# A change to a kernel

A Trainium2 kernel in Tile for eight cores. Each change is traced through the code before it is run; then its result is given, and at the end why.

## The inputs

From the reference program:

~~~python
D_MODEL = 2048
BATCH = 1
SEQ = 256
DEPTH = 1
MIX_WIDTH = D_MODEL
DA_WIDTH = MIX_WIDTH // 2
RW_WIDTH = MIX_WIDTH - DA_WIDTH
DA_HEADS = 8
DA_V_DIM = DA_WIDTH // DA_HEADS
DA_QK_DIM = DA_V_DIM // 2
RW_HEAD_SIZE = 64
RW_HEADS = RW_WIDTH // RW_HEAD_SIZE
RW_DECAY_LORA = 64
RW_A_LORA = 64
RW_GATE_LORA = 160
IN_COLS = 3 * DA_WIDTH + 3 * RW_WIDTH
Q_BLOCK = 128
N_GROUPS = 4
EXPERTS_PER_GROUP = 8
N_EXPERTS = N_GROUPS * EXPERTS_PER_GROUP
TOP_K_IN_GROUP = 2
D_EXPERT = 512
MOE_BLOCK = 128
NORM_EPS = 1e-6
LN_X_EPS = 64e-5
kernel_name = 'hybrid_diffattn_rwkv7_hmoe'
~~~

The reference program's inputs, by name, type and shape, before any split over the cores:

~~~text
x: bfloat16 [1, 256, 2048]
g_mix: bfloat16 [1, 2048]
w_in: bfloat16 [1, 2048, 6144]
w_out: bfloat16 [1, 2048, 2048]
da_lambda_q1: bfloat16 [1, 64]
da_lambda_k1: bfloat16 [1, 64]
da_lambda_q2: bfloat16 [1, 64]
da_lambda_k2: bfloat16 [1, 64]
da_subln_g: bfloat16 [1, 128]
rw_mu_x: bfloat16 [1, 3, 2048]
rw_mu_rkv: bfloat16 [1, 3, 1024]
rw_w0: bfloat16 [1, 1024]
rw_w1: bfloat16 [1, 2048, 64]
rw_w2: bfloat16 [1, 64, 1024]
rw_a0: bfloat16 [1, 1024]
rw_a1: bfloat16 [1, 2048, 64]
rw_a2: bfloat16 [1, 64, 1024]
rw_g1: bfloat16 [1, 2048, 160]
rw_g2: bfloat16 [1, 160, 1024]
rw_k_k: bfloat16 [1, 1024]
rw_k_a: bfloat16 [1, 1024]
rw_r_k: bfloat16 [1, 16, 64]
rw_ln_w: bfloat16 [1, 1024]
rw_ln_b: bfloat16 [1, 1024]
g_ffn: bfloat16 [1, 2048]
moe_w_group: bfloat16 [1, 2048, 4]
moe_b_group: bfloat16 [1, 4]
moe_w_expert: bfloat16 [1, 2048, 32]
moe_b_expert: bfloat16 [1, 4, 8]
moe_w_gate: bfloat16 [1, 32, 2048, 512]
moe_w_up: bfloat16 [1, 32, 2048, 512]
moe_w_down: bfloat16 [1, 32, 512, 2048]
g_final: bfloat16 [2048]
~~~

## The kernel

This version passes the check below. Parts that the changes do not touch are left out, as marked.

~~~python
import math
import numpy as np
import ml_dtypes
from concourse import mybir
import concourse.bass as bass
from concourse.masks import make_identity
BF = mybir.dt.bfloat16
F32 = mybir.dt.float32
F32R = mybir.dt.float32r
ALU = mybir.AluOpType
ACT = mybir.ActivationFunctionType
AX = mybir.AxisListType
GROUP = [list(range(8))]
DEPSYNC = mybir.DependencyInfo(mybir.DependencyClass.Sync, mybir.DependencyReason.DATA)
LAM_INIT = 0.8 - 0.6 * math.exp(0.0)
CH = 64
def input_shard_spec():
    E = ("core_a", "core_b", "hbm")
    return {
        "w_out": (None, None, E),
        "rw_w1": (None, None, E), "rw_a1": (None, None, E), "rw_g1": (None, None, E),
        "rw_w2": (None, None, E), "rw_a2": (None, None, E), "rw_g2": (None, None, E),
        "rw_mu_rkv": (None, None, E),
        "rw_w0": (None, E), "rw_a0": (None, E), "rw_k_k": (None, E), "rw_k_a": (None, E),
        "rw_ln_w": (None, E), "rw_ln_b": (None, E), "rw_r_k": (None, E, None),
        "g_ffn": (None, E), "g_final": (E,),
        "moe_w_group": (None, E, None), "moe_w_expert": (None, E, None),
# ... lines 28 to 30 left out
def _consts():
    p = np.arange(128)[:, None]
    f = np.arange(128)[None, :]
    same = (p // 64) == (f // 64)
# ... lines 35 to 45 left out
    cols += [c1, c2]
    cb = np.concatenate([c.astype(np.float32) for c in cols], axis=1).astype(ml_dtypes.bfloat16)
    al = np.zeros((8, 128, 256), np.float32)
    j = np.arange(256)[None, :]
    for c in range(8):
        d = (128 + np.arange(128)[:, None]) - j
        al[c] = np.where(d >= 0, -(2.0 ** -(c + 1)) * d, -1e30)
    return cb, al
def kernel(tc, ins, outs):
    nc = tc.nc
    V, S, P, T, D = nc.vector, nc.scalar, nc.gpsimd, nc.tensor, nc.sync
# ... lines 57 to 60 left out
    K = 1024
    Q, R1, RING, WK = 0, 32 * K, 84 * K, 148 * K
    class Place:
        def __init__(self, pool, segs):
            self.pool, self.segs, self.named = pool, [list(x) for x in segs], {}
        def tile(self, shape, dt, name, offset=None):
            nb = (int(np.prod(shape[1:])) * (2 if dt == BF else 4) + 31) // 32 * 32
            if offset is None and name in self.named:
                offset = self.named[name]
            if offset is None:
                seg = next(x for x in self.segs if x[0] + nb <= x[1])
                offset = seg[0]
                seg[0] += nb
                self.named[name] = offset
            return self.pool.tile(list(shape), dt, name=name, offset=offset)
    with tc.sbuf_pool(name="keep", bufs=1) as kp, tc.sbuf_pool(name="arena", bufs=1) as ar:
        pA_cm, pD_cm = tc.psum_pool(name="psA", bufs=6), tc.psum_pool(name="psD", bufs=2)
        pools = {"A": pA_cm.__enter__(), "D": pD_cm.__enter__()}
        ep = Place(ar, [])
        wk = Place(ar, [(WK, WK + 38 * K)])
        def ps(shape=(128, 512), dt=F32, w="A"):
            n = int(np.prod(shape[1:]))
            full = pools[w].tile([128, 512 if dt == F32 else 1024], dt, tag="bank", name="bank")
            ap = full[0:shape[0], 0:n]
            if len(shape) == 3:
                ap = ap.rearrange("p (a b) -> p a b", a=shape[1])
            elif len(shape) == 4:
                ap = ap.rearrange("p (a b c) -> p a b c", a=shape[1], b=shape[2])
            return ap
        idb_t = kp.tile([128, 128], BF, name="idb_t")
        idf_t = kp.tile([128, 128], F32, name="idf_t")
        idb, idf = idb_t[:], idf_t[:]
        for t_ in (idb, idf):
            P.memset(t_, 0.0)
            make_identity(nc, t_, nomemset=True)
        xt = ep.tile([128, 2, 2048], BF, name="xt", offset=RING + 32 * K)
        for b in range(2):
            D.dma_start(out=xt[:, b], in_=ins["x"][0, b * 128:(b + 1) * 128, :])
        gm = wk.tile([128, 16], BF, name="gm")
        S.dma_start(out=gm[:], in_=ins["g_mix"][0].rearrange("(p k) -> p k", p=128))
        mux = wk.tile([128, 3, 16], BF, name="mux")
        S.dma_start(out=mux[:], in_=ins["rw_mu_x"][0].rearrange("m (p k) -> p m k", p=128))
        lr = ep.tile([128, 16 * 36], BF, name="lr", offset=RING + 40 * K)
        l_w = lr[:, 0:128].rearrange("p (k c) -> p k c", k=16)
        l_a = lr[:, 128:256].rearrange("p (k c) -> p k c", k=16)
        l_g = lr[:, 256:576].rearrange("p (k c) -> p k c", k=16)
        S.dma_start(out=l_w, in_=ins["rw_w1"][0].rearrange("(p k) c -> p k c", p=128))
        S.dma_start(out=l_a, in_=ins["rw_a1"][0].rearrange("(p k) c -> p k c", p=128))
        S.dma_start(out=l_g, in_=ins["rw_g1"][0].rearrange("(p k) c -> p k c", p=128))
        S.preload_act_table_set("natural_log_exp_and_others")
        WB = RING + 48 * K
        wb = {q: ep.tile([128, 16, 128], BF, name=f"wb{q}", offset={3: R1, 4: R1 + 4 * K, 5: R1 + 8 * K, 0: WB, 1: WB + 4 * K, 2: WB + 8 * K}[q]) for q in (3, 4, 5, 0, 1, 2)}
        win = {q: ep.tile([128, 16, 128], F32R, name=f"win{q}", offset=o) for q, o in ((3, R1 + 28 * K), (4, R1 + 36 * K), (5, R1 + 44 * K), (0, Q + 16 * K), (1, Q + 24 * K))}
        win2_off = R1 + 36 * K
        def load_win(q):
            return D.dma_start(out=wb[q][:], in_=ins["w_in"][0].rearrange("(p k) c -> p k c", p=128)[:, :, bass.ds(pid * 128 + 1024 * q, 128)])
        load_win(3)
        cb = kp.tile([128, cb_np.shape[1]], BF, name="cb")
        D.dma_start(out=cb[:], in_=cb_d[:, :])
        load_win(4)
        load_win(5)
        pr = wk.tile([16, 128], BF, name="pr")
        P.memset(pr[:], 0.0)
        def load_pr():
            P.dma_start(out=pr[0:3, :], in_=ins["rw_mu_rkv"][0])
            for i, n in enumerate(("rw_w0", "rw_a0", "rw_k_k", "rw_k_a", "rw_ln_w", "rw_ln_b")):
                P.dma_start(out=pr[3 + i:4 + i, :], in_=ins[n][0:1, :])
            P.dma_start(out=pr[9:10, :], in_=ins["rw_r_k"][0].rearrange("h n -> (h n)").rearrange("(o n) -> o n", o=1))
        w2w = kp.tile([128, 128], BF, name="w2w")
        w2a = kp.tile([128, 128], BF, name="w2a")
        g2 = kp.tile([128, 2, 128], BF, name="g2")
        V.memset(w2w[:], 0.0)
        V.memset(w2a[:], 0.0)
        V.memset(g2[:], 0.0)
        D.dma_start(out=w2w[0:64, :], in_=ins["rw_w2"][0])
        D.dma_start(out=w2a[64:128, :], in_=ins["rw_a2"][0])
        D.dma_start(out=g2[0:80], in_=ins["rw_g2"][0].rearrange("(p two) c -> p two c", two=2))
        load_win(0)
        m_su = cb[:, 0:128]
        m_si = cb[:, 128:256]
        m_lev = [cb[:, 384 + 128 * i:512 + 128 * i] for i in range(6)]
        m_rank = cb[:, 1152:1280]
        eps_t = kp.tile([128, 6], F32, name="eps_t")
        for i, v in enumerate((1e-6, 64e-5, 0.0, 1.0, -0.5)):
            V.memset(eps_t[:, i:i + 1], v)
        eps6, eps_ln, one_b, mhalf = eps_t[:, 0:1], eps_t[:, 1:2], eps_t[:, 3:4], eps_t[:, 4:5]
        ones_t = kp.tile([128, 128], F32, name="ones_t")
        V.memset(ones_t[:], 1.0)
        ones = ones_t[:]
        onesb_t = kp.tile([128, 128], BF, name="onesb_t")
        V.memset(onesb_t[:], 1.0)
        onesb = onesb_t[:]
        iot_t = kp.tile([128, 64], F32, name="iot_t")
        P.iota(iot_t[:], pattern=[[1, 64]], base=0, channel_multiplier=0, allow_small_or_imprecise_dtypes=True)
        iot = iot_t[:]
        rev_t = kp.tile([128, 8], F32, name="rev_t")
        V.tensor_scalar(rev_t[:], iot[:, 0:8], -1.0, 8.0, op0=ALU.mult, op1=ALU.add)
        rev8 = rev_t[:]
        estk_t = wk.tile([128, 64], F32, name="estk_t")
        rst_t = wk.tile([128, 4, 64], F32, name="rst_t")
# ... lines 161 to 163 left out
        sc = wk.tile([128, 257], F32, name="sc")
        V.memset(sc[:, 0:1], 0.0)
        raws = [wk.tile([128, 257], F32, name=f"raw{i}") for i in range(3)]
        for t_ in raws:
            V.memset(t_[:, 0:1], 0.0)
        zwa = wk.tile([128, 256], F32, name="zwa")
        zg = wk.tile([128, 2, 256], F32, name="zg")
        V.memset(zg[:], 0.0)
        LW = ep.tile([128, 16, 128], F32R, name="LW", offset=R1 + 12 * K)
        zsrc = ep.tile([128, 16, 56], F32, name="zsrc", offset=R1 + 20 * K)
        P.memset(zsrc[:], 0.0)
        P.tensor_copy(LW[:, :, 72:128], zsrc[:])
        for j, (l, o, n) in enumerate(((l_w, 0, 8), (l_a, 8, 8), (l_g, 16, 20))):
            P.tensor_copy(LW[:, :, o:o + n], l)
            P.tensor_tensor(LW[:, :, 36 + o:36 + o + n], l, mux[:, j, :].unsqueeze(2).to_broadcast([128, 16, n]), op=ALU.mult)
        load_pr()
        AZ, RZ, BZ, KZ, VZ, YZ = (wk.tile([128, 4, 2, CH], F32, name=n) for n in ("AZ", "RZ", "BZ", "KZ", "VZ", "YZ"))
        qz = wk.tile([128, 2, 256], F32, name="qz")
        kd = wk.tile([128, 256], F32, name="kd")
        vd = ep.tile([128, 256], F32, name="vd", offset=R1 + 50 * K)
        vt = wk.tile([128, 2, 128], F32, name="vt")
        cfx = wk.tile([128, 3, 128], F32, name="cfx")
        P.tensor_copy(cfx[:, 1:3].rearrange("p a f -> p (a f)"), cb[:, 1280:1536])
        P.tensor_copy(cfx[:, 0], cb[:, 256:384])
        blk1, c1, c2 = cfx[:, 0], cfx[:, 1], cfx[:, 2]
        w2wf, w2af, g2f = (wk.tile(sh, F32, name=n) for n, sh in (("w2wf", [128, 128]), ("w2af", [128, 128]), ("g2f", [128, 2, 128])))
        P.tensor_copy(w2wf[:], w2w[:])
        P.tensor_copy(w2af[:], w2a[:])
        P.tensor_copy(g2f[:], g2[:])
        ENG = mybir.EngineType
        ms = tc.manual_schedule(engines={ENG.PE, ENG.Activation, ENG.DVE, ENG.Pool})
        ms.__enter__()
        gmf = wk.tile([128, 16], F32, name="gmf")
        V.tensor_copy(gmf[:], gm[:])
        XT = ep.tile([128, 16, 256], F32R, name="XT", offset=Q)
        ssx = wk.tile([128, 2], F32, name="ssx")
        junk = ep.tile([128, 2048], BF, name="junk", offset=RING + 44 * K)
        def evac(k, k4):
            kt = k4 * 4 + k
            if k4 % 2:
                S.activation(XT[:, kt, :], pts[k4][:, k, :], ACT.Copy, scale=gmf[:, kt:kt + 1])
            else:
                V.tensor_scalar(XT[:, kt, :], pts[k4][:, k, :], gmf[:, kt:kt + 1], None, op0=ALU.mult)
        ko = [4 * k4 + k for k in range(4) for k4 in range(4)]
        def mm(pp, w, i0, i1):
            for i in range(i0, i1):
                T.matmul(pp, lhsT=w[:, ko[i], :], rhs=XT[:, ko[i], :], start=(i == 0), stop=(i == 15))
        V.tensor_copy(win[3][:, 0:8], wb[3][:, 0:8])
        P.tensor_copy(win[3][:, 8:16], wb[3][:, 8:16])
        S.activation(junk[:], xt[:, 0, :], ACT.Square, accum_out=ssx[:, 0:1])
        pts = [ps((128, 4, 256), BF) for _ in range(4)]
        for b in range(2):
            for k4 in range(4):
                for k in range(4):
                    T.transpose(pts[k4][:, k, b * 128:(b + 1) * 128], xt[:, b, k4 * 4 + k::16], idb)
        for k in range(4):
            for k4 in range(4):
                evac(k, k4)
        S.activation(junk[:], xt[:, 1, :], ACT.Square, accum_out=ssx[:, 1:2])
        S.copy(win[4][:], wb[4][:])
        V.tensor_copy(win[5][:], wb[5][:])
        pr0 = ps((128, 256))
        pl = ps((128, 256))
        mm(pr0, win[3], 0, 16)
        mm(pl, LW, 0, 16)
        lnx = wk.tile([128, 2], F32, name="lnx")
        rsx = wk.tile([128, 2], F32, name="rsx")
        S.activation(lnx[:], ssx[:], ACT.Ln, bias=eps6, scale=1.0 / 2048)
        S.activation(rsx[:], lnx[:], ACT.Exp, scale=-0.5)
        dg = ep.tile([128, 2, 128], F32, name="dg", offset=RING + 60 * K)
        for b in range(2):
            V.tensor_scalar(dg[:, b, :], idf, rsx[:, b:b + 1], None, op0=ALU.mult)
        V.tensor_tensor(estk_t[:], idf[:, 0:64], idf[:, 64:128], op=ALU.add)
        estk = estk_t[:]
        prb = ps((128, 256))
        T.matmul(prb, lhsT=ones, rhs=dg[:].rearrange("p b c -> p (b c)"), start=True, stop=True)
        rbc = kp.tile([128, 256], F32, name="rbc")
        S.copy(rbc[:], prb)
        ppt = ps((128, 16), BF)
        T.transpose(ppt, pr[:], idb[0:16, 0:16])
        prm = kp.tile([128, 16], F32, name="prm")
        V.tensor_copy(prm[:], ppt)
        c_mu = [prm[:, i:i + 1] for i in range(3)]
        c_w0, c_a0 = prm[:, 3:4], prm[:, 4:5]
        c_kk, c_ka, c_lnw, c_lnb, c_rk = (prm[:, i:i + 1] for i in (5, 6, 7, 8, 9))
        omka = kp.tile([128, 1], F32, name="omka")
        V.tensor_scalar(omka[:], c_ka, -1.0, 1.0, op0=ALU.mult, op1=ALU.add)
        pp1 = ps((128, 256))
        V.tensor_tensor(sc[:, 1:257], pl, rbc[:], op=ALU.mult)
        pz = ps((128, 256))
        T.matmul(pz, lhsT=c1, rhs=sc[:, 1:257], start=True, stop=False)
        T.matmul(pz, lhsT=c2, rhs=sc[:, 0:256], start=False, stop=True)
        mm(pp1, win[4], 0, 16)
        zl = wk.tile([128, 256], F32, name="zl")
        ze = ep.tile([128, 256], F32, name="ze", offset=RING + 61 * K)
        V.tensor_scalar(ze[:], pz, -40.0, None, op0=ALU.max)
        V.tensor_scalar(ze[0:32, :], ze[0:32, :], 2.0, None, op0=ALU.mult)
        S.activation(ze[:], ze[:], ACT.Exp, scale=-1.0)
        S.copy(zl[32:64, :], pz[32:64, :])
        S.activation(ze[:], ze[:], ACT.Ln, bias=one_b)
        S.activation(zl[0:32, :], ze[0:32, :], ACT.Exp, scale=-1.0)
        S.activation(zl[64:96, :], ze[64:96, :], ACT.Exp, scale=-1.0)
        zl_done = V.tensor_scalar(zl[0:32, :], zl[0:32, :], 2.0, -1.0, op0=ALU.mult, op1=ALU.add)
        with tc.collective(replica_groups=GROUP, shared_outs=[zwa[:], zg[:]], sems=1) as cc:
            (recv,) = cc.sems
            inc = 0
            for dst, src in ((zwa[0:64, :], zl[0:8, :]), (zwa[64:128, :], zl[32:40, :]),
                             (zg[0:80, 0, :], zl[64:74, :]), (zg[0:80, 1, :], zl[74:84, :])):
                inc += cc.remote_dma_broadcast_einops(dst, src, remote_sem=recv, repeat="R p f -> S (R p) f")
            cc.wait_inc(recv, inc, acquire=[zwa[:], zg[:]])
        for t_ in (BZ, KZ, VZ, AZ, RZ):
            P.memset(t_[:], 0.0)
        P.memset(qz[:], 0.0)
        P.memset(YZ[:], 0.0)
        P.tensor_copy(win[0][:], wb[0][:])
        tc.add_manual_dep(load_win(1).ins, zl_done.ins.name, DEPSYNC, reason="the broadcast first")
        load_win(2)
        pr2 = wk.tile([4, 128], BF, name="pr2")
        V.memset(pr2[:], 0.0)
        D.dma_start(out=pr2[0:1, :], in_=ins["da_subln_g"][0:1, :])
        D.dma_start(out=pr2[1:3, :], in_=ins["g_ffn"][0].rearrange("(a n) -> a n", a=2))
        lamr = wk.tile([1, 4, 64], BF, name="lamr")
        for i, n in enumerate(("da_lambda_q1", "da_lambda_k1", "da_lambda_q2", "da_lambda_k2")):
            D.dma_start(out=lamr[:, i, :], in_=ins[n][0:1, :])
        alib = wk.tile([128, 256], F32, name="alib")
        D.dma_start(out=alib[:], in_=al_d[bass.ds(pid, 1)].rearrange("o p f -> (o p) f"))
        wo = kp.tile([128, 16, 256], BF, name="wo")
        D.dma_start(out=wo[:], in_=ins["w_out"][0].rearrange("(k p) c -> p k c", p=128))
        xs = kp.tile([128, 2, 256], BF, name="xs")
        D.dma_start(out=xs[:], in_=ins["x"][0].rearrange("(b p) c -> p b c", p=128)[:, :, bass.ds(pid * 256, 256)])
        wr = kp.tile([128, 2, 36], BF, name="wr")
        D.dma_start(out=wr[:, :, 0:4], in_=ins["moe_w_group"][0].rearrange("(a p) g -> p a g", p=128))
        D.dma_start(out=wr[:, :, 4:36], in_=ins["moe_w_expert"][0].rearrange("(a p) g -> p a g", p=128))
        grow = kp.tile([1, 512], BF, name="grow")
        D.dma_start(out=grow[:, 0:256], in_=ins["g_ffn"][0:1, :])
        D.dma_start(out=grow[:, 256:512], in_=ins["g_final"].rearrange("(o n) -> o n", o=1))
        brow = kp.tile([1, 36], BF, name="brow")
        D.dma_start(out=brow[:, 0:4], in_=ins["moe_b_group"][0:1, :])
        D.dma_start(out=brow[:, 4:36], in_=ins["moe_b_expert"][0].rearrange("g e -> (g e)").rearrange("(o n) -> o n", o=1))
        wdmas = []
        def load_piece(kind, e, off):
            w = ar.tile([128, 8192], BF, name=f"w{kind}{e}", offset=off)
            w = w.rearrange("p (k c) -> p k c", k=4 if kind == "d" else 16)
            if kind == "d":
                src = ins["moe_w_down"][0, e].rearrange("(k p) c -> p k c", p=128)
                parts = [(w[:, q], src[:, q]) for q in range(4)]
            else:
                src = ins["moe_w_gate" if kind == "g" else "moe_w_up"][0, e].rearrange("(k p) c -> p k c", p=128)
                parts = [(w[:, 4 * q:4 * q + 4], src[:, 4 * q:4 * q + 4]) for q in range(4)]
            for o, i in parts:
                dm = D.dma_start(out=o, in_=i)
                if len(wdmas) >= 2:
                    tc.add_manual_dep(dm.ins, wdmas[-2].ins.name, DEPSYNC, reason="pace")
# ... lines 317 to 320 left out
        for pr_ in range(2):
            for e in (2 * pr_, 2 * pr_ + 1):
                order += [("g", e), ("u", e)]
            order += [("d", 2 * pr_), ("d", 2 * pr_ + 1)]
        slots = [RING + 16 * K * i for i in range(4)] + [Q, Q + 16 * K, R1 + 36 * K, WK] + [RING + 16 * K * i for i in range(4)]
        def load_next(n):
            for _ in range(n):
                i = len(wseq)
                load_piece(*order[i], slots[i])
        load_next(3)
        def shifted(i, pp):
            raw = raws[i]
            V.tensor_tensor(raw[:, 1:257], pp, rbc[:], op=ALU.mult)
            df = wk.tile([128, 256], F32, name="df")
            V.tensor_tensor(df[:], raw[:, 0:256], raw[:, 1:257], op=ALU.subtract)
            o = wk.tile([128, 256], F32, name=f"rkv{i}")
            V.scalar_tensor_tensor(o[:], df[:], c_mu[i], raw[:, 1:257], op0=ALU.mult, op1=ALU.add)
            return o
        r_ = shifted(0, pr0)
        k_ = shifted(1, pp1)
        pp2 = ps((128, 256))
        mm(pp2, win[5], 0, 3)
        win[2] = ep.tile([128, 16, 128], F32R, name="win2", offset=win2_off)
        P.tensor_copy(win[1][:], wb[1][:])
        S.copy(win[2][:], wb[2][:])
        load_next(1)
        moff = [R1]
        m2off = [R1 + 22 * K]
        def wt(name, shape=(128, 256), dt=F32, at=None):
            nb = int(np.prod(shape[1:])) * (2 if dt == BF else 4)
            nb = (nb + 31) // 32 * 32
            o = moff[0] if at is None else at
            if at is None:
                moff[0] += nb
            return ep.tile(list(shape), dt, name=name, offset=o)
        def wt2(name, shape=(128, 256), dt=F32):
            nb = (int(np.prod(shape[1:])) * (2 if dt == BF else 4) + 31) // 32 * 32
            m2off[0] += nb
            return ep.tile(list(shape), dt, name=name, offset=m2off[0] - nb)
        da = {}
        def da_steps():
            for q in range(3):
                pq = ps((128, 256), w="D")
                for i in range(4):
                    mm(pq, win[q], 4 * i, 4 * i + 4)
                    yield
                if q == 0:
                    for j in range(2):
                        V.tensor_tensor(qz[64 * j:64 * j + 64, j, :], pq[64 * j:64 * j + 64, :], rbc[64 * j:64 * j + 64, :], op=ALU.mult)
                else:
                    V.tensor_tensor((kd if q == 1 else vd)[:], pq, rbc[:], op=ALU.mult)
            lam4 = wk.tile([1, 2, 64], F32, name="lam4")
            V.tensor_tensor(lam4[:], lamr[:, 0::2, :], lamr[:, 1::2, :], op=ALU.mult)
            lams = wk.tile([1, 2], F32, name="lams")
            V.tensor_reduce(lams[:], lam4[:], axis=AX.X, op=ALU.add)
            S.activation(lams[:], lams[:], ACT.Exp)
            lamn = wk.tile([1, 1], F32, name="lamn")
            V.tensor_tensor(lamn[:], lams[:, 1:2], lams[:, 0:1], op=ALU.subtract)
            V.tensor_scalar(lamn[:], lamn[:], -LAM_INIT, None, op0=ALU.add)
            ppt2 = ps((128, 4), BF, w="D")
            T.transpose(ppt2, pr2[:], idb[0:4, 0:4])
            prm2 = kp.tile([128, 4], F32, name="prm2")
            V.tensor_copy(prm2[:], ppt2)
            da["prm2"] = prm2
            plm = ps((128, 1), w="D")
            T.matmul(plm, lhsT=ones[0:1, :], rhs=lamn[:], start=True, stop=True)
            nlam = wk.tile([128, 1], F32, name="nlam")
            V.tensor_copy(nlam[:], plm)
            csub = wk.tile([128, 1], F32, name="csub")
            V.tensor_scalar(csub[:], prm2[:, 0:1], 1.0 - LAM_INIT, None, op0=ALU.mult)
            pvt = ps((128, 2, 128), w="D")
            for b in range(2):
                T.transpose(pvt[:, b], vd[:, b * 128:(b + 1) * 128], idf)
            S.copy(vt[:], pvt)
            yield
            aT = wt("aT", (128, 2, 256), at=da_off + 6144)
            smt = [wt(f"sm{qb}", (128, 2, 256), at=da_off + 2048 + 2048 * qb) for qb in range(2)]
            for qb in (1, 0):
                nk = 128 * (qb + 1)
                sm = smt[qb]
                mx = wk.tile([128, 2], F32, name=f"mx{qb}")
                zz = wk.tile([128, 2], F32, name=f"zz{qb}")
                for j in range(2):
                    psc = ps((128, 256), w="D")
                    T.matmul(psc[:, 0:nk], lhsT=qz[:, j, qb * 128:(qb + 1) * 128], rhs=kd[:, 0:nk], start=True, stop=True)
                    V.scalar_tensor_tensor(sm[:, j, 0:nk], psc[:, 0:nk], 0.125, alib[:, 256 - nk:256], op0=ALU.mult, op1=ALU.add)
                V.tensor_reduce(mx[:], sm[:, :, 0:nk], axis=AX.X, op=ALU.max, negate=True)
# ... lines 408 to 414 left out
            for qb in (1, 0):
                for kb in range(qb + 1):
                    pt = ps((128, 128), w="D")
                    T.transpose(pt, smt[qb][:, 0, kb * 128:(kb + 1) * 128], idf)
                    S.copy(aT[:, kb, qb * 128:(qb + 1) * 128], pt)
                yield
            po = ps((128, 256), w="D")
# ... lines 422 to 424 left out
            oda, osq = wt("oda", at=da_off + 8192), wt("osq", at=da_off + 9216)
            S.copy(oda[:], po)
            V.tensor_tensor(osq[:], oda[:], oda[:], op=ALU.mult)
            yield
            pos = ps((128, 256), w="D")
# ... lines 430 to 433 left out
            odh = wk.tile([128, 2, 256], BF, name="odh")
            S.copy(odh[:, 0], oda[:])
            V.tensor_tensor(odh[:, 1], oda[:], odh[:, 0], op=ALU.subtract)
            da["odh"] = odh
            yield
        steps = da_steps()
        def fill(n):
            for _ in range(n):
                next(steps, None)
        kk, sq, rn = wt("kk"), wt("sq"), wt("rn")
        S.activation(sq[:], k_[:], ACT.Square, scale=c_kk)
        mm(pp2, win[5], 3, 10)
        pss = ps((128, 256))
        T.matmul(pss, lhsT=blk1, rhs=sq[:], start=True, stop=True)
# ... lines 448 to 450 left out
        V.scalar_tensor_tensor(kk[:], k_[:], c_kk, rn[:], op0=ALU.mult, op1=ALU.mult)
        mm(pp2, win[5], 10, 16)
        fill(2)
        pwa = ps((128, 2, 256))
        T.matmul(pwa[:, 0], lhsT=w2wf[:], rhs=zwa[:], start=True, stop=True)
        T.matmul(pwa[:, 1], lhsT=w2af[:], rhs=zwa[:], start=True, stop=True)
        da_off = moff[0]
        sg2 = wt("sg2", (128, 2, 256))
# ... lines 459 to 476 left out
        def c4(ap):
            return ap.rearrange("p (c s) -> p c s", c=4)
        def f2(ap):
            return ap.rearrange("p h s -> p (h s)")
        hsl = [slice(0, 64), slice(64, 128)]
        AR = wt("AR", (128, 4, 2, CH))
        V.tensor_tensor(AR[:, :, 0], c4(kke[:]), c4(ecl[:]), op=ALU.mult)
        for h, sl in enumerate(hsl):
            V.tensor_tensor(BZ[sl, :, h, :], c4(bv[sl, :]), c4(encl[sl, :]), op=ALU.mult)
        V.tensor_tensor(AR[:, :, 1], c4(r_[:]), c4(ecl[:]), op=ALU.mult)
        for h, sl in enumerate(hsl):
            P.tensor_tensor(KZ[sl, :, h, :], c4(k2[sl, :]), c4(encl[sl, :]), op=ALU.mult)
        v_ = shifted(2, pp2)
        fill(10)
        load_next(2)
        RBT, AKT, RKT = wt("RBT", (128, 4, 128)), wt("AKT", (128, 4, 128)), wt("RKT", (128, 4, 128))
        pB, pK = ps((128, 4, 2, 64)), ps((128, 4, 2, 64))
        def products(zt, pp):
            for c in range(4):
                T.matmul(pp[:, c].rearrange("p a t -> p (a t)"), lhsT=f2(zt[:, c]), rhs=AR[:, c].rearrange("p a t -> p (a t)"), start=True, stop=True)
        products(BZ, pB)
        def expand(eng, dst, src, mask, cs=slice(0, 4)):
            n = cs.stop - cs.start
            return eng.tensor_tensor(dst.rearrange("p c (h t) -> p c h t", h=2), src[:, cs].unsqueeze(2).to_broadcast([128, n, 2, 64]),
                                     mask.rearrange("p (h t) -> p h t", h=2).unsqueeze(1).to_broadcast([128, n, 2, 64]), op=ALU.mult)
        lev_off = moff[0]
        NTc = wt("NTc", (128, 4, 64))
        ntl = [wt(f"ntl{i}", (128, 4, 128), F32R if i else F32) for i in range(6)]
        expand(V, ntl[0][:], pB[:, :, 0], m_lev[0])
        S.copy(NTc[:], pB[:, :, 0])
        expand(V, ntl[1][:], pB[:, :, 0], m_lev[1])
        DG = wt("DG", (128, 4, 128), at=da_off)
        for i in range(2, 6):
            expand(P, ntl[i][:], NTc, m_lev[i])
        for c in range(4):
            P.tensor_scalar(DG[:, c], idf, ecl[:, 64 * c + 63:64 * c + 64], None, op0=ALU.mult)
        fill(1)
        products(KZ, pK)
        for h, sl in enumerate(hsl):
            S.copy(VZ[sl, :, h, :], c4(v_[sl, :]))
            S.copy(AZ[sl, :, h, :], AR[sl, :, 0])
            S.copy(RZ[sl, :, h, :], AR[sl, :, 1])
        idbc = idb.unsqueeze(1).to_broadcast([128, 2, 128])
        st = []
        for hf in range(2):
            cs = slice(2 * hf, 2 * hf + 2)
            TT = wt(f"TT0_{hf}", (128, 2, 128), F32R)
            V.tensor_tensor(TT[:], ntl[0][:, cs], idbc, op=ALU.add)
# ... lines 525 to 527 left out
            TM = wt(f"TM0_{hf}", (128, 2, 128), F32R)
            V.tensor_tensor(TM[:], pt, idbc, op=ALU.add)
            st.append([TT, TM])
        WW = [wt(f"WW{hf}", (128, 2, 128), F32R) for hf in range(2)]
        TTn = [wt(f"TT1_{hf}", (128, 2, 128), F32R) for hf in range(2)]
        TMn = [wt(f"TM1_{hf}", (128, 2, 128), F32R) for hf in range(2)]
        TTL = wt("TTL", (128, 4, 128), at=R1 + 14 * K)
        BT, KT = wt("BT", (128, 4, 128)), wt("KT", (128, 4, 128))
        XX, Vt = wt("XX", (128, 4, 192)), wt("Vt", (128, 4, 64), at=R1 + 2 * K)
        def side_dve(i):
            if i < 4:
                pp, a, dst = ((pK, 0, AKT), (pB, 1, RBT), (pK, 1, RKT))[i - 1]
                expand(V, dst[:], pp[:, :, a], m_si if a else m_su)
        def side(i):
            if i == 1:
                pvt = ps((128, 4, 64))
                for c in range(4):
                    T.matmul(pvt[:, c], lhsT=f2(VZ[:, c]), rhs=estk, start=True, stop=True)
                S.copy(Vt[:], pvt)
            elif i in (2, 3, 4):
                src, dst = ((AZ, XX[:, :, 64:192]), (BZ, BT[:]), (KZ, KT[:]))[i - 2]
                pt = ps((128, 4, 128))
                for c in range(4):
                    if src is AZ:
                        T.transpose(pt[:, c], f2(src[:, c]), idf)
                    else:
                        T.matmul(pt[:, c], lhsT=f2(src[:, c]), rhs=DG[:, c], start=True, stop=True)
                S.copy(dst, pt)
            if i == 2:
                pak = ps((128, 4, 64))
                for c in range(4):
                    T.matmul(pak[:, c], lhsT=AKT[:, c], rhs=Vt[:, c], start=True, stop=True)
                S.copy(XX[:, :, 0:64], pak)
        for i in range(1, 6):
            last = i == 5
            for hf in range(2):
# ... lines 564 to 566 left out
                V.tensor_tensor(WW[hf][:], pwm, idbc, op=ALU.add)
            fill(1)
            side_dve(i)
            for hf in range(2):
                TT, TM = st[hf]
                W = WW[hf]
# ... lines 573 to 575 left out
                if last:
                    (S.copy if hf else V.tensor_copy)(TTL[:, 2 * hf:2 * hf + 2], pt2)
                    continue
                pt1 = ps((128, 2, 128))
                for c in range(2):
                    T.matmul(pt1[:, c], lhsT=TT[:, c], rhs=W[:, c], start=True, stop=True)
                S.copy(TMn[hf][:], pt1)
                (S.copy if hf else V.tensor_copy)(TTn[hf][:], pt2)
                st[hf] = [TTn[hf], TMn[hf]]
                TTn[hf], TMn[hf] = TT, TM
            side(i)
            fill(1)
        CG, AH, Bc = wt2("CG", (128, 4, 192)), wt2("AH", (128, 4, 256)), wt2("Bc", (128, 4, 64))
        m2off[0] = R1 + 35 * K
        for c in range(4):
            pcg = ps((128, 192))
            T.matmul(pcg, lhsT=TTL[:, c], rhs=XX[:, c], start=True, stop=True)
            (V.tensor_copy if c % 2 else S.copy)(CG[:, c], pcg)
        fill(2)
        Sb = wt("Sb", (128, 64), at=R1)
        for c in range(4):
            if c < 3:
                pb = ps((128, 64))
                T.matmul(pb, lhsT=KT[:, c], rhs=Vt[:, c], start=True, stop=False)
                T.matmul(pb, lhsT=BT[:, c], rhs=CG[:, c, 0:64], start=False, stop=True)
                S.copy((Bc[:, c] if c else Sb[:]), pb)
            if c:
                pah = ps((128, 2, 128))
# ... lines 604 to 606 left out
                if c < 3:
                    V.tensor_tensor(AH[:, c, 0:128], pah[:, 0], DG[:, c], op=ALU.add)
                V.tensor_tensor(AH[:, c, 128:256], pah[:, 1], f2(RZ[:, c]), op=ALU.add)
        fill(100)
        OD = ep.tile([128, 8, 2, 256], BF, name="OD", offset=R1 + 5 * K)
        odh = da["odh"]
# ... lines 613 to 623 left out
        def y_first(c):
            py = ps((128, 64), w="A" if c < 2 else "D")
            T.matmul(py, lhsT=RKT[:, c], rhs=Vt[:, c], start=True, stop=False)
            T.matmul(py, lhsT=RBT[:, c], rhs=CG[:, c, 0:64], start=False, stop=(c == 0))
            pys.append(py)
# ... lines 629 to 634 left out
        for c in range(4):
            if c:
                T.matmul(pys[c], lhsT=AH[:, c, 128:256], rhs=Ss[c - 1][:], start=False, stop=True)
            (V.tensor_copy if c % 2 else S.copy)(Yt[:, c], pys[c])
        pbo = ps((128, 256))
        T.matmul(pbo, lhsT=blk1, rhs=bo[:], start=True, stop=True)
        pg = ps((128, 256))
        for q in range(2):
            T.matmul(pg, lhsT=g2f[:, q], rhs=zg[:, q], start=(q == 0), stop=(q == 1))
        S.copy(gt[:], pg)
        mn, vr = wt2("mn", (128, 4)), wt2("vr", (128, 4))
        yc, y2 = wt2("yc", (128, 4, 64)), wt2("y2", (128, 4, 64))
# ... lines 647 to 653 left out
        V.tensor_scalar(bnv[:], bnv[:], c_lnb, None, op0=ALU.add)
        fill(3)
        for h, sl in enumerate(hsl):
            V.tensor_tensor(YZ[sl, :, h, :], yc[sl], vr[sl].unsqueeze(2).to_broadcast([64, 4, 64]), op=ALU.mult)
        pyc = ps((128, 4, 64))
        for c in range(4):
            T.matmul(pyc[:, c], lhsT=f2(YZ[:, c]), rhs=estk, start=True, stop=True)
        orw, orh = wt2("orw"), wt2("orh", (128, 2, 256), BF)
        V.scalar_tensor_tensor(orw[:], pyc.rearrange("p c s -> p (c s)"), c_lnw, bnv[:], op0=ALU.mult, op1=ALU.add)
        V.tensor_tensor(orw[:], orw[:], gt[:], op=ALU.mult)
        S.copy(orh[:, 0], orw[:])
        V.tensor_tensor(orh[:, 1], orw[:], orh[:, 0], op=ALU.subtract)
        OR = wt("OR", (128, 8, 2, 256), BF, at=lev_off)
        with tc.collective(replica_groups=GROUP, shared_outs=[OR[:]], sems=1) as cc:
# ... lines 668 to 670 left out
            cc.wait_inc(recv, inc, acquire=[OR[:]])
        load_next(2)
        ms.__exit__(None, None, None)
        phs = [ps((128, 256), w="D") for b in range(2)]
        for src, i0 in ((OD, 0), (OR, 8)):
            for b in range(2):
                for i in range(8):
                    for hl in range(2):
                        T.matmul(phs[b], lhsT=src[:, i, hl, b * 128:(b + 1) * 128], rhs=wo[:, i0 + i, :],
                                 start=(i0 == 0 and i == 0 and hl == 0), stop=(i0 == 8 and i == 7 and hl == 1))
        hs = kp.tile([128, 2, 256], F32, name="hs")
# ... lines 682 to 686 left out
        pools["A"] = pE_cm.__enter__()
        wk = Place(ar, [(WK + 16 * K, WK + 38 * K), (R1 + 33 * K, R1 + 36 * K)])
        HA_o, XE_o, DN_o, MO_o = R1, R1 + 8 * K, R1 + 8 * K + 8256, R1 + 16 * K + 8256
        def wt(name, shape=(128, 256), dt=F32):
            return wk.tile(list(shape), dt, name=name)
        pgr = ps((128, 512))
        T.matmul(pgr, lhsT=onesb[0:1, :], rhs=grow[:], start=True, stop=True)
        gbc = kp.tile([128, 2, 256], F32, name="gbc")
        S.copy(gbc[:].rearrange("p a f -> p (a f)"), pgr)
        pbr = ps((128, 36))
        T.matmul(pbr, lhsT=onesb[0:1, :], rhs=brow[:], start=True, stop=True)
        bbc = kp.tile([128, 36], F32, name="bbc")
        S.copy(bbc[:], pbr)
        wrf = kp.tile([128, 2, 36], F32, name="wrf")
        for a in range(2):
# ... lines 702 to 706 left out
        hT = wk.tile([128, 2, 256], F32, name="hT")
        S.copy(hT[:], pht.rearrange("p a b c -> p a (b c)"))
        lgs = wk.tile([128, 2, 37], F32, name="lgs")
        plg = ps((128, 2, 36))
# ... lines 711 to 714 left out
        hsq = wk.tile([128, 256], F32, name="hsq")
        for b in range(2):
            S.activation(hsq[:], hs[:, b], ACT.Square, accum_out=lgs[:, b, 36:37])
        hg = wk.tile([128, 2, 256], BF, name="hg")
        P.tensor_tensor(hg[:], hs[:], gbc[:, 0].unsqueeze(1).to_broadcast([128, 2, 256]), op=ALU.mult)
        LG = wk.tile([128, 8, 74], F32, name="LG")
        HA = wk.tile([128, 8, 512], BF, name="HA", offset=HA_o)
# ... lines 722 to 737 left out
        def bc(ap, n):
            return ap.unsqueeze(2).to_broadcast([128, 2, n])
        def first_argmax(x, n, nm):
            m, eq, m2 = wt(f"{nm}m", (128, 2)), wt(f"{nm}e", (128, 2, n)), wt(f"{nm}m2", (128, 2))
            V.tensor_reduce(m[:], x, axis=AX.X, op=ALU.max)
            V.tensor_tensor(eq[:], x, bc(m[:], n), op=ALU.is_equal)
            V.tensor_tensor(eq[:], eq[:], rev8[:, 0:n].unsqueeze(1).to_broadcast([128, 2, n]), op=ALU.mult)
            V.tensor_reduce(m2[:], eq[:], axis=AX.X, op=ALU.max)
            V.tensor_tensor(eq[:], eq[:], bc(m2[:], n), op=ALU.is_equal)
            return m, eq
# ... lines 748 to 792 left out
        Pg = wk.tile([128, 2, 4, 64], BF, name="Pg")
        Pw = wk.tile([128, 2, 4, 64], BF, name="Pw")
# ... lines 795 to 798 left out
        PT_ = wk.tile([128, 2, 256], BF, name="PT_")
        ppw = ps((128, 2, 2, 128), BF)
        for pr_ in range(2):
            for b in range(2):
                T.transpose(ppw[:, pr_, b], Pw[:, b, 2 * pr_:2 * pr_ + 2].rearrange("p e s -> p (e s)"), idb)
        S.copy(PT_[:], ppw.rearrange("p a b c -> p a (b c)"))
        XE = wk.tile([128, 16, 256], BF, name="XE", offset=XE_o)
        for k2_ in range(8):
# ... lines 807 to 813 left out
            else:
                S.copy(XE[:, 2 * k2_:2 * k2_ + 2], px)
        HD = wk.tile([128, 4, 4, 128], BF, name="HD")
        P.memset(HD[:], 0.0)
        DN = wk.tile([128, 2, 2048], BF, name="DN", offset=DN_o)
        sgs = [wk.tile([128, 4, 64], F32, name=f"sg{i}") for i in range(2)]
        load_next(4)
        for pr_ in range(2):
            for e in (2 * pr_, 2 * pr_ + 1):
# ... lines 823 to 836 left out
            for n in range(4):
                pd = ps((128, 512))
                i = 0
                for e in (2 * pr_, 2 * pr_ + 1):
                    for j in range(4):
                        T.matmul(pd, lhsT=HD[:, e, j, :], rhs=wseq["d", e][:, j, n * 512:(n + 1) * 512], start=(i == 0), stop=(i == 7))
                        i += 1
                (S.copy if n % 2 else V.tensor_copy)(DN[:, pr_, n * 512:(n + 1) * 512], pd)
        MO = wk.tile([128, 8, 2, 256], BF, name="MO", offset=MO_o)
        for n in range(4):
            for b in range(2):
                pm = ps((128, 2, 256))
                for pr_ in range(2):
                    T.matmul(pm.rearrange("p a f -> p (a f)"), lhsT=PT_[:, pr_, b * 128:(b + 1) * 128], rhs=DN[:, pr_, n * 512:(n + 1) * 512], start=(pr_ == 0), stop=(pr_ == 1))
                (S.copy if b else V.tensor_copy)(MO[:, 2 * n:2 * n + 2, b, :], pm)
        MR = wk.tile([128, 8, 512], BF, name="MR", offset=DN_o)
        with tc.collective(replica_groups=GROUP, shared_outs=[MR[:]], sems=1) as cc:
# ... lines 854 to 859 left out
        yf = wk.tile([128, 2, 256], F32, name="yf")
        V.tensor_tensor(yf[:], pf, hs[:], op=ALU.add)
        fin = wk.tile([128, 260], F32, name="fin")
# ... lines 863 to 865 left out
        FA = wk.tile([128, 8, 258], F32, name="FA", offset=XE_o)
# ... lines 867 to 874 left out
        OUT = wk.tile([128, 2, 8, 256], BF, name="OUT", offset=HA_o)
# ... lines 876 to 884 left out
~~~

## The check

Each version is built for the chip and then run in the instruction-level simulator with its race detector on. The run must end, and the outputs must be finite and agree with the reference within bounds. A version can fail by a data race, a semaphore race, a deadlock, NaN or inf, wrong values, a read of memory that it has not written, or a refusal by the build. The simulator fills memory that was never written with NaN and refuses most reads of bytes that still belong to an earlier tile. Tile gives a tile its slot at its first write; tiles of one tag take their slots in the order in which the code first writes them, while other ready work may be reordered; a deadlock over slots is found when the kernel is built.

## Change 1, to the kernel above

~~~diff
--- before.py
+++ after.py
@@ -122,10 +122,10 @@
         pr = wk.tile([16, 128], BF, name="pr")
         P.memset(pr[:], 0.0)
         def load_pr():
-            P.dma_start(out=pr[0:3, :], in_=ins["rw_mu_rkv"][0])
+            D.dma_start(out=pr[0:3, :], in_=ins["rw_mu_rkv"][0])
             for i, n in enumerate(("rw_w0", "rw_a0", "rw_k_k", "rw_k_a", "rw_ln_w", "rw_ln_b")):
-                P.dma_start(out=pr[3 + i:4 + i, :], in_=ins[n][0:1, :])
-            P.dma_start(out=pr[9:10, :], in_=ins["rw_r_k"][0].rearrange("h n -> (h n)").rearrange("(o n) -> o n", o=1))
+                D.dma_start(out=pr[3 + i:4 + i, :], in_=ins[n][0:1, :])
+            D.dma_start(out=pr[9:10, :], in_=ins["rw_r_k"][0].rearrange("h n -> (h n)").rearrange("(o n) -> o n", o=1))
         w2w = kp.tile([128, 128], BF, name="w2w")
         w2a = kp.tile([128, 128], BF, name="w2a")
         g2 = kp.tile([128, 2, 128], BF, name="g2")
@@ -135,7 +135,7 @@
         D.dma_start(out=w2w[0:64, :], in_=ins["rw_w2"][0])
         D.dma_start(out=w2a[64:128, :], in_=ins["rw_a2"][0])
         D.dma_start(out=g2[0:80], in_=ins["rw_g2"][0].rearrange("(p two) c -> p two c", two=2))
-        load_win(0)
+        load_pr()
         m_su = cb[:, 0:128]
         m_si = cb[:, 128:256]
         m_lev = [cb[:, 384 + 128 * i:512 + 128 * i] for i in range(6)]
@@ -176,20 +176,14 @@
         for j, (l, o, n) in enumerate(((l_w, 0, 8), (l_a, 8, 8), (l_g, 16, 20))):
             P.tensor_copy(LW[:, :, o:o + n], l)
             P.tensor_tensor(LW[:, :, 36 + o:36 + o + n], l, mux[:, j, :].unsqueeze(2).to_broadcast([128, 16, n]), op=ALU.mult)
-        load_pr()
         AZ, RZ, BZ, KZ, VZ, YZ = (wk.tile([128, 4, 2, CH], F32, name=n) for n in ("AZ", "RZ", "BZ", "KZ", "VZ", "YZ"))
         qz = wk.tile([128, 2, 256], F32, name="qz")
         kd = wk.tile([128, 256], F32, name="kd")
         vd = ep.tile([128, 256], F32, name="vd", offset=R1 + 50 * K)
         vt = wk.tile([128, 2, 128], F32, name="vt")
         cfx = wk.tile([128, 3, 128], F32, name="cfx")
-        P.tensor_copy(cfx[:, 1:3].rearrange("p a f -> p (a f)"), cb[:, 1280:1536])
-        P.tensor_copy(cfx[:, 0], cb[:, 256:384])
         blk1, c1, c2 = cfx[:, 0], cfx[:, 1], cfx[:, 2]
         w2wf, w2af, g2f = (wk.tile(sh, F32, name=n) for n, sh in (("w2wf", [128, 128]), ("w2af", [128, 128]), ("g2f", [128, 2, 128])))
-        P.tensor_copy(w2wf[:], w2w[:])
-        P.tensor_copy(w2af[:], w2a[:])
-        P.tensor_copy(g2f[:], g2[:])
         ENG = mybir.EngineType
         ms = tc.manual_schedule(engines={ENG.PE, ENG.Activation, ENG.DVE, ENG.Pool})
         ms.__enter__()
@@ -208,8 +202,7 @@
         def mm(pp, w, i0, i1):
             for i in range(i0, i1):
                 T.matmul(pp, lhsT=w[:, ko[i], :], rhs=XT[:, ko[i], :], start=(i == 0), stop=(i == 15))
-        V.tensor_copy(win[3][:, 0:8], wb[3][:, 0:8])
-        P.tensor_copy(win[3][:, 8:16], wb[3][:, 8:16])
+        P.tensor_copy(win[3][:, 0::2], wb[3][:, 0::2])
         S.activation(junk[:], xt[:, 0, :], ACT.Square, accum_out=ssx[:, 0:1])
         pts = [ps((128, 4, 256), BF) for _ in range(4)]
         for b in range(2):
@@ -220,12 +213,20 @@
             for k4 in range(4):
                 evac(k, k4)
         S.activation(junk[:], xt[:, 1, :], ACT.Square, accum_out=ssx[:, 1:2])
-        S.copy(win[4][:], wb[4][:])
-        V.tensor_copy(win[5][:], wb[5][:])
+        V.tensor_copy(win[3][:, 1::2], wb[3][:, 1::2])
+        P.tensor_copy(cfx[:, 1:3].rearrange("p a f -> p (a f)"), cb[:, 1280:1536])
+        P.tensor_copy(cfx[:, 0], cb[:, 256:384])
+        for t_ in (BZ, KZ, VZ, AZ, RZ):
+            P.memset(t_[:], 0.0)
+        P.memset(qz[:], 0.0)
+        P.memset(YZ[:], 0.0)
+        P.tensor_copy(w2wf[:], w2w[:])
+        P.tensor_copy(w2af[:], w2a[:])
+        P.tensor_copy(g2f[:], g2[:])
         pr0 = ps((128, 256))
         pl = ps((128, 256))
+        mm(pl, LW, 0, 16)
         mm(pr0, win[3], 0, 16)
-        mm(pl, LW, 0, 16)
         lnx = wk.tile([128, 2], F32, name="lnx")
         rsx = wk.tile([128, 2], F32, name="rsx")
         S.activation(lnx[:], ssx[:], ACT.Ln, bias=eps6, scale=1.0 / 2048)
@@ -237,6 +238,7 @@
         estk = estk_t[:]
         prb = ps((128, 256))
         T.matmul(prb, lhsT=ones, rhs=dg[:].rearrange("p b c -> p (b c)"), start=True, stop=True)
+        V.tensor_copy(win[4][:], wb[4][:])
         rbc = kp.tile([128, 256], F32, name="rbc")
         S.copy(rbc[:], prb)
         ppt = ps((128, 16), BF)
@@ -254,6 +256,7 @@
         T.matmul(pz, lhsT=c1, rhs=sc[:, 1:257], start=True, stop=False)
         T.matmul(pz, lhsT=c2, rhs=sc[:, 0:256], start=False, stop=True)
         mm(pp1, win[4], 0, 16)
+        S.copy(win[5][:, 0:8], wb[5][:, 0:8])
         zl = wk.tile([128, 256], F32, name="zl")
         ze = ep.tile([128, 256], F32, name="ze", offset=RING + 61 * K)
         V.tensor_scalar(ze[:], pz, -40.0, None, op0=ALU.max)
@@ -271,12 +274,8 @@
                              (zg[0:80, 0, :], zl[64:74, :]), (zg[0:80, 1, :], zl[74:84, :])):
                 inc += cc.remote_dma_broadcast_einops(dst, src, remote_sem=recv, repeat="R p f -> S (R p) f")
             cc.wait_inc(recv, inc, acquire=[zwa[:], zg[:]])
-        for t_ in (BZ, KZ, VZ, AZ, RZ):
-            P.memset(t_[:], 0.0)
-        P.memset(qz[:], 0.0)
-        P.memset(YZ[:], 0.0)
-        P.tensor_copy(win[0][:], wb[0][:])
-        tc.add_manual_dep(load_win(1).ins, zl_done.ins.name, DEPSYNC, reason="the broadcast first")
+        tc.add_manual_dep(load_win(0).ins, zl_done.ins.name, DEPSYNC, reason="the broadcast first")
+        load_win(1)
         load_win(2)
         pr2 = wk.tile([4, 128], BF, name="pr2")
         V.memset(pr2[:], 0.0)
@@ -288,7 +287,8 @@
         alib = wk.tile([128, 256], F32, name="alib")
         D.dma_start(out=alib[:], in_=al_d[bass.ds(pid, 1)].rearrange("o p f -> (o p) f"))
         wo = kp.tile([128, 16, 256], BF, name="wo")
-        D.dma_start(out=wo[:], in_=ins["w_out"][0].rearrange("(k p) c -> p k c", p=128))
+        dwo = D.dma_start(out=wo[:], in_=ins["w_out"][0].rearrange("(k p) c -> p k c", p=128))
+        tc.add_manual_dep(dwo.ins, zl_done.ins.name, DEPSYNC, reason="the broadcast first")
         xs = kp.tile([128, 2, 256], BF, name="xs")
         D.dma_start(out=xs[:], in_=ins["x"][0].rearrange("(b p) c -> p b c", p=128)[:, :, bass.ds(pid * 256, 256)])
         wr = kp.tile([128, 2, 36], BF, name="wr")
@@ -336,14 +336,13 @@
             o = wk.tile([128, 256], F32, name=f"rkv{i}")
             V.scalar_tensor_tensor(o[:], df[:], c_mu[i], raw[:, 1:257], op0=ALU.mult, op1=ALU.add)
             return o
+        S.copy(win[5][:, 8:16], wb[5][:, 8:16])
         r_ = shifted(0, pr0)
         k_ = shifted(1, pp1)
         pp2 = ps((128, 256))
+        P.tensor_copy(win[0][:], wb[0][:])
         mm(pp2, win[5], 0, 3)
         win[2] = ep.tile([128, 16, 128], F32R, name="win2", offset=win2_off)
-        P.tensor_copy(win[1][:], wb[1][:])
-        S.copy(win[2][:], wb[2][:])
-        load_next(1)
         moff = [R1]
         m2off = [R1 + 22 * K]
         def wt(name, shape=(128, 256), dt=F32, at=None):
@@ -486,9 +485,9 @@
         V.tensor_tensor(AR[:, :, 1], c4(r_[:]), c4(ecl[:]), op=ALU.mult)
         for h, sl in enumerate(hsl):
             P.tensor_tensor(KZ[sl, :, h, :], c4(k2[sl, :]), c4(encl[sl, :]), op=ALU.mult)
+        P.tensor_copy(win[1][:], wb[1][:])
         v_ = shifted(2, pp2)
-        fill(10)
-        load_next(2)
+        fill(2)
         RBT, AKT, RKT = wt("RBT", (128, 4, 128)), wt("AKT", (128, 4, 128)), wt("RKT", (128, 4, 128))
         pB, pK = ps((128, 4, 2, 64)), ps((128, 4, 2, 64))
         def products(zt, pp):
@@ -510,7 +509,9 @@
             expand(P, ntl[i][:], NTc, m_lev[i])
         for c in range(4):
             P.tensor_scalar(DG[:, c], idf, ecl[:, 64 * c + 63:64 * c + 64], None, op0=ALU.mult)
-        fill(1)
+        P.tensor_copy(win[2][:], wb[2][:])
+        load_next(1)
+        fill(4)
         products(KZ, pK)
         for h, sl in enumerate(hsl):
             S.copy(VZ[sl, :, h, :], c4(v_[sl, :]))
@@ -585,6 +586,8 @@
                 TTn[hf], TMn[hf] = TT, TM
             side(i)
             fill(1)
+            if i == 3:
+                load_next(2)
         CG, AH, Bc = wt2("CG", (128, 4, 192)), wt2("AH", (128, 4, 256)), wt2("Bc", (128, 4, 64))
         m2off[0] = R1 + 35 * K
         for c in range(4):
~~~

### Trace

1. The hunks in order.
- `load_pr` moves to the sync queue and is called where `load_win(0)` stood (tile `pr`).
- The Pool copies into `cfx`, `w2wf`, `w2af`, `g2f` leave the prologue.
- `win[3]` is cast in even and odd k-tiles by Pool and Vector. The memsets of `BZ`..`YZ` and the moved Pool copies follow.
- `mm(pl, ...)` goes before `mm(pr0, ...)` (PSUM tag "bank").
- `win[4]` goes to Vector; `win[5]` becomes two Scalar halves.
- `load_win(0)` now waits for `zl_done`; `dwo` gains the same edge.
- The `win[0]`, `win[1]`, `win[2]` casts go to Pool, each later than before. `load_next(1)` follows `win[2]`.
- `fill(10)` becomes `fill(2)` and `fill(1)` becomes `fill(4)`; `load_next(2)` moves to the end of trip `i == 3`.

2. `load_pr`. `P.memset(pr[:], 0.0)` writes `pr` first; the eight row DMAs follow as tracked writers. `T.transpose(ppt, pr[:], ...)` reads later. Rows 0–2, 3–8 and 9 are unchanged, so this closes on the memset and the tracked write.

3. `win[3]`. Is every k-tile written? `0::2` gives 0,2,..,14 and `1::2` gives 1,3,..,15: 16 in all, before `mm(pr0, win[3], 0, 16)`. Both are SBUF casts that Pool and Vector may do.

4. `cfx`. `c1` and `c2` are first read by the `pz` matmuls; the Pool copies now stand before `pr0 = ps(...)`, still earlier. `blk1` is first read at `pss`, `w2wf` and `w2af` at `pwa`, `g2f` at `pg`. All are traced after the writers, and the Pool work from the `win[3]` cast up to `pr0 = ps(...)` reads only `wb[3]`, `cb`, `w2w`, `w2a`, `g2`. No cycle arises.

5. Bank tag. First writes now run `pts` 0–3, `pl`, `pr0`: six banks. `prb` then takes the bank of a `pts` tile, whose evacuations on S and V stand earlier in code. `ppt`, `pz`, `pp1` take the other three. `pp2` needs `pl` or a later bank; `pl` is freed by the `sc` multiply. This closes.

6. Loads. `load_win(0)` waits on `zl_done`, a Vector instruction that needs only `pz` and the Scalar activations. The only Pool reader of `wb[0]` comes after `shifted(1, ...)`. Nothing before `zl_done` needs `wb[0]`. The piece at slot 3, `RING + 48 * K`, covers `wb[0..2]`; `load_next(1)` now stands after the `win[2]` cast, the last read of them. Closed.

7. How far is the projection generator driven? Each q yields 4 times, so 12 steps finish q = 0, 1, 2, and step 13 writes `vd` and copies `vt`. Before: 2 + 10 + 1 = 13 steps ahead of the `st` loop. After: 2 + 2 + 4 = 8 visible steps, ending with q = 1. In the level loop, trip i = 1 gives steps 9 and 10, i = 2 gives 11 and 12, i = 3 gives 13 and 14. So `mm(pq, win[2], ...)` runs during trips 1 and 2. `load_next(2)` at the end of i = 3 overwrites `XT`, `win[0]`, `win[1]` after step 12, which fits.

8. Does anything else want `win[2]`'s bytes meanwhile? `win2_off = R1 + 36 * K`, and 16·128·4 = 8 KiB, so it holds R1+36K to R1+44K. The `wt` tiles grow from R1: `kk`, `sq`, `rn` 3K; `sg2` 2K; then h KiB from the left-out lines 459–476; `AR` 2K; `RBT`, `AKT`, `RKT` 6K. Thus `lev_off` = 13 + h. `NTc` (1K) and six `ntl` (12K) end at 26 + h; the `TT0`/`TM0` tiles end at 30 + h; `WW` ends at 32 + h; `TTn` at 34 + h; `TMn` at 36 + h.

9. What is h? The left-out part cannot be read. Names that later lines use, `ecl`, `encl`, `kke`, `bv`, `k2`, have no printed definition, and 1K each would give about 5. Printed offsets point to 9: `m2off = [R1 + 22 * K]` then equals `lev_off`, `m2off[0] = R1 + 35 * K` equals the end of `ntl`, and `TTL` at `R1 + 14 * K` sits exactly on `AR`. Then `BT`, `KT` take 45–49K and `XX` 49–52K, the end of R1's 52K region. The fit is an inference, but four separate offsets agree.

10. With h = 9: `TT0_0` 35–36K, `TM0_0` 36–37K, `TT0_1` 37–38K, `TM0_1` 38–39K, `WW` 39–41K, `TTn` 41–43K, `TMn` 43–45K. `TM0_0` lies inside `win[2]`. Its first write, `V.tensor_tensor(TM[:], pt, idbc, op=ALU.add)`, stands before the level loop, while `win[2]` still has readers in steps 9–12. The slot therefore waits for the release of `win[2]`, that is, for PE matmuls of trip 2.

11. Can those matmuls run first? PE, Vector, Scalar and Pool are under `tc.manual_schedule`, so they keep traced order. `TM0_0` blocks Vector, and the `WW` adds of trip 1 queue behind it. In trip 1 PE reaches `rhs=W[:, c]` for `pt1`, which needs `WW`, before trip 2's `mm(pq, win[2], ...)`. PE waits for Vector; Vector waits for PE. Any h from 3 up still puts `TMn` or an earlier tile of trip 1 into the range: at h = 5, `TTn` is at 37–39K, written at the end of trip 1, and trip 2's PE work reads it through `st`. Left-out fills could alter the step count, but 2 + 10 = 12 before the old `load_next(2)` suits none.

12. A second overlap: `vd` at `R1 + 50 * K` is now first written at step 13 in trip 3, whereas `XX` (49–52K at h = 9) is written by `side(2)` and read at `pcg` after the loop. `vd` would wait for `XX`'s readers, which come later in order: a second cycle of the same kind.

13. Weighing. Casts, loads, PSUM order and the piece slots close. The q = 2 projection was postponed past the first writes of tiles that share `win[2]`'s bytes, on engines held to code order. The cycle does not depend on timing, and slot waits are resolved while building, so a deadlock is expected there before any value is computed. The remaining doubt is the size of the left-out tiles.

Verdict before the run: it deadlocks (chance of passing: 10 in 100).

### Result

The version deadlocked.

~~~text
concourse.bass_interp.DeadlockException: Deadlock detected!
Tile HD_1269 (needed by I-1270, InstMemset from kernel.py::820) is waiting for a slot of tag 'offset=179840 bytes=4096 bufs=1 align_bytes=32' of pool 'arena' (bufs=1); live tiles on the bytes of that tag's free slots: alib_400, g2f_219, lamr_395, pr2_391.
Tile TM0_0_595 (needed by I-596, InstTensorTensor from kernel.py::530) is waiting for a slot of tag 'offset=69632 bytes=1024 bufs=1 align_bytes=32' of pool 'arena' (bufs=1); live tiles on the bytes of that tag's free slots: win2_446.
Tile wd0_773 (needed by I-774, InstDMACopy from kernel.py::314) is waiting for a slot of tag 'offset=0 bytes=16384 bufs=1 align_bytes=32' of pool 'arena' (bufs=1); all of that tag's slots are held by XT_224.
If the tiles on a line above must be live at the same time, raise bufs= for their tag or give some of them another tag.
If tiles on the same bytes must be live at the same time, give one of them other bytes, for example with offset= or a larger ring window.
Core 0, ins I-598, InstTensorTensor from kernel.py::525 deadlocked waiting for instruction I-596, InstTensorTensor from kernel.py::530 to start in instruction I-598
Core 0, ins I-603, InstTensorTensor from kernel.py::530 deadlocked waiting for instruction I-598, InstTensorTensor from kernel.py::525 to start in instruction I-603
Core 0, ins I-616, InstMatmult from kernel.py::567 deadlocked waiting for instruction I-596, InstTensorTensor from kernel.py::530 to complete in instruction I-616
Core 0, ins I-617, InstMatmult from kernel.py::567 deadlocked waiting for instruction I-596, InstTensorTensor from kernel.py::530 to complete in instruction I-617
Core 0, ins I-617, InstMatmult from kernel.py::567 deadlocked waiting for instruction I-616, InstMatmult from kernel.py::567 to start in instruction I-617
Core 0, ins I-618, InstTensorTensor from kernel.py::568 deadlocked waiting for instruction I-617, InstMatmult from kernel.py::567 to complete in instruction I-618
[cut]
~~~

## Trying a fix

Steps 10 and 11 found it: 69632 is `R1 + 36 * K`, where `TM0_0_595` waits for `win2_446`. The `HD_1269` and `wd0_773` lines follow from that stop. The cut list confirms the queued Vector and PE work. Step 12's `vd` against `XX` needs the same cure.

~~~diff
--- before.py
+++ after.py
@@ -512,5 +512,5 @@
         P.tensor_copy(win[2][:], wb[2][:])
         load_next(1)
-        fill(4)
+        fill(9)
         products(KZ, pK)
         for h, sl in enumerate(hsl):
~~~

Two, two and nine steps give 13, the old total ahead of the `st` loop. All `win[2]` matmuls then precede `TM0_0`, and `vd` is written and transposed before `XX`. Later attention steps regain their old places. PE now waits for the later Pool cast of `win[2]`, whose inputs come only from earlier work. No offset moves and two D banks still suffice; a hidden race in the delayed loads or left-out lines remains possible. Chance of passing: 85 in 100.

The patched version passed the check.

The run confirms that `fill(9)` cures the deadlock; the patched version was not run on a chip. The step total ahead of the `st` loop is 13 again. The patch keeps the moved loads and casts but gives up part of the change: the q = 2 groups no longer fall in level trips 1 and 2, and PE waits for the Pool cast of `win[2]` before `products(KZ)`. `vd` against `XX` was not run alone.

## Why change 1 failed

What decides is that tiles placed by offset on the same bytes keep their first writes in program order, each waiting for the last use of the earlier one, while `manual_schedule` keeps the listed engines in code order. The message shows both: `TM0_0_595` waits for bytes that `win2_446` still holds, and `I-598` waits for `I-596` to start. Before the change, `fill(2)`, `fill(10)` and `fill(1)` protected these lines: every read of `win[2]` stood ahead of the `st` loop.

On a chip. The build stops while the instructions are being ordered, so no program exists and nothing reaches a chip.

The trace in hindsight. The forecast was right. Steps 9–11 decided it, with step 8's layout: the 9K that step 9 inferred, because lines were left out, is confirmed by the slot address in the message.

One detail of step 11 is off: "PE reaches `rhs=W[:, c]` for `pt1`". The code order it gives holds, but PE stops earlier, at the left-out matmuls of trip 1 that feed the `WW` add; the message shows them waiting for the write of `TM0_0` directly. Step 1 also says that the `win[0]`, `win[1]` and `win[2]` casts go to Pool; the first two were on Pool already, and only `win[2]` moves there, from Scalar. Nothing in the verdict rests on that.

Step 12's second cycle (`vd` at `R1 + 50 * K` under `XX`) is not in the printed part of the message and was not run alone. The patched version avoids it without moving a tile: step 13 again stands ahead of the `st` loop, so `vd` is written and transposed before `XX` is first written.

To carry over. When reader work is postponed in a manually ordered Tile kernel, list every tile whose fixed offset shares bytes with the postponed operands and outputs. For each tile first written after a postponed operand on its bytes, check that this write still comes after the operand's last read. For each postponed output, check that the last use of every tile now first written before it on its bytes comes before the output's first write. Where the order is broken, the build deadlocks if the use that must finish first itself waits, through data or engine order, for the blocked write.
